# A change to a kernel

A Trainium2 kernel in raw Bass. Each change is traced through the code before it is run; then its result is given, and at the end why.

## The inputs

From the reference program:

~~~python
D_MODEL = 1024
BATCH = 1
SEQ = 1024
DEPTH = 1
NORM_EPS = 1e-6
RWKV_HEAD = 64
RWKV_HEADS = 8
RWKV_DIM = RWKV_HEADS * RWKV_HEAD
DECAY_LORA = 64
ICLR_LORA = 64
GATE_LORA = 160
GN_EPS = 64e-5
MLA_HEADS = 8
Q_LORA = 256
KV_LORA = 128
NOPE_DIM = 64
ROPE_DIM = 32
V_DIM = 64
ROPE_THETA = 10000.0
Q_BLOCK = 128
D_FF = 4 * D_MODEL
RWKV_SIZES = (RWKV_DIM, RWKV_DIM, RWKV_DIM, DECAY_LORA, ICLR_LORA, GATE_LORA)
RWKV_COLS = 3 * RWKV_DIM + DECAY_LORA + ICLR_LORA + GATE_LORA
IN_SIZES = (RWKV_COLS, Q_LORA, KV_LORA, ROPE_DIM, D_MODEL, D_MODEL)
IN_COLS = RWKV_COLS + Q_LORA + KV_LORA + ROPE_DIM + 2 * D_MODEL
kernel_name = 'hybrid_rwkv7_mla_gated_block'
_drawn_inputs = setup_inputs
def setup_inputs(seed: int = 0) -> dict:
    key = jax.random.key(seed)
    ks = jax.random.split(key, 32)
    f32 = jnp.float32
    L = DEPTH
    def nrm(k, shape, scale):
        return jax.random.normal(k, shape, f32) * scale
    def gain(k, shape):
        return 1.0 + 0.05 * jax.random.normal(k, shape, f32)
    return {
        'x': jax.random.normal(ks[0], (BATCH, SEQ, D_MODEL), f32),
        'positions': jnp.broadcast_to(jnp.arange(SEQ, dtype=jnp.int32)[None, :], (BATCH, SEQ)),
        'norm_mix': gain(ks[1], (L, D_MODEL)),
        'w_in': nrm(ks[2], (L, D_MODEL, IN_COLS), D_MODEL ** -0.5),
        'mu_shift': jax.random.uniform(ks[3], (L, RWKV_COLS), f32, 0.0, 1.0),
        'w0': jax.random.uniform(ks[4], (L, RWKV_DIM), f32, -6.0, 1.0),
        'w_up': nrm(ks[5], (L, DECAY_LORA, RWKV_DIM), 0.5 * DECAY_LORA ** -0.5),
        'a0': nrm(ks[6], (L, RWKV_DIM), 0.5),
        'a_up': nrm(ks[7], (L, ICLR_LORA, RWKV_DIM), 0.5 * ICLR_LORA ** -0.5),
        'g_up': nrm(ks[8], (L, GATE_LORA, RWKV_DIM), GATE_LORA ** -0.5),
        'k_k': 0.85 + 0.05 * jax.random.normal(ks[9], (L, RWKV_DIM), f32),
        'k_a': gain(ks[10], (L, RWKV_DIM)),
        'r_k': nrm(ks[11], (L, RWKV_HEADS, RWKV_HEAD), 0.1),
        'ln_w': gain(ks[12], (L, RWKV_DIM)),
        'ln_b': nrm(ks[13], (L, RWKV_DIM), 0.02),
        'w_o_rwkv': nrm(ks[14], (L, RWKV_DIM, D_MODEL), RWKV_DIM ** -0.5),
        'q_norm': gain(ks[15], (L, Q_LORA)),
        'w_uq': nrm(ks[16], (L, Q_LORA, MLA_HEADS * (NOPE_DIM + ROPE_DIM)), Q_LORA ** -0.5),
        'kv_norm': gain(ks[17], (L, KV_LORA)),
        'w_ukv': nrm(ks[18], (L, KV_LORA, MLA_HEADS * (NOPE_DIM + V_DIM)), KV_LORA ** -0.5),
        'w_o_mla': nrm(ks[19], (L, MLA_HEADS * V_DIM, D_MODEL), (MLA_HEADS * V_DIM) ** -0.5),
        'w_out': nrm(ks[20], (L, D_MODEL, D_MODEL), D_MODEL ** -0.5),
        'norm_ffn': gain(ks[21], (L, D_MODEL)),
        'w_ff_up': nrm(ks[22], (L, D_MODEL, D_FF), D_MODEL ** -0.5),
        'w_ff_down': nrm(ks[23], (L, D_FF, D_MODEL), D_FF ** -0.5),
        'norm_final': gain(ks[24], (D_MODEL,)),
    }
def setup_inputs(seed=0):
    import zlib
    import numpy as np
    out = dict(_drawn_inputs(seed))
    spreads = {}
    factors = {'w_up': 7.22,
     'k_k': 29.616,
     'k_a': 3.076,
     'ln_w': 17.054,
     'ln_b': 40.959,
     'q_norm': 8.0,
     'kv_norm': 8.0,
     'norm_ffn': 3.563,
     'r_k': 3.512}
    for name, (base, spread) in spreads.items():
        noise = np.random.default_rng([zlib.crc32(name.encode()), seed]).standard_normal(out[name].shape)
        drawn = base * np.exp(spread * noise) if base else spread * noise
        out[name] = jnp.asarray(drawn.astype(out[name].dtype))
    for name, factor in factors.items():
        out[name] = (out[name] * factor).astype(out[name].dtype)
    return out
~~~

## The kernel

This version passes the check below. Parts that the changes do not touch are left out, as marked.

~~~python
import numpy as np
import concourse.bass as bass
from concourse import mybir
from contextlib import ExitStack
F32, F32R, I32 = mybir.dt.float32, mybir.dt.float32r, mybir.dt.int32
ALU = mybir.AluOpType
ACT = mybir.ActivationFunctionType
AXX = mybir.AxisListType.X
P = 128
T, D, FF = 1024, 1024, 4096
NT, KD, NF = T // P, D // P, FF // P
HALF = 512
# ... lines 13 to 24 left out
NC = T // CH
BL = 32
NG = FF // (2 * P)
GC = 2 * D // P
# ... lines 29 to 42 left out
WINDOWS = [("z", 12), ("z", 0), ("z", 4), ("z", 8), ("z", 13), ("z", 1), ("z", 5), ("z", 9), ("z", 14),
           ("z", 2), ("z", 6), ("z", 10), ("g", 2), ("z", 3), ("z", 7), ("z", 11)] + [("g", q) for q in range(3, GC) if q != KD]
NW = len(WINDOWS)
# ... lines 46 to 76 left out
        self.sem, self.base, self.n = sem, 0, 0
# ... lines 78 to 87 left out
class Again:
    def __init__(self, sem, start):
        self.sem, self.start = sem, start
    def __call__(self, n):
        return self.sem, self.start + n
# ... lines 93 to 100 left out
UP_AT = {wp: n for n, wp in enumerate(UP_ORDER)}
# ... lines 102 to 104 left out
for _n, _wp in enumerate(UP_ORDER):
# ... lines 106 to 111 left out
ADDED = {cg: n + 1 for n, cg in enumerate(add_order())}
# ... lines 113 to 121 left out
def down_loads(s):
    return sum(1 + sum(at is not None for at in DOWN[t // NS][1:3]) for t in range(s % 2, s + 1, 2))
def down_sums(s):
    return sum(DOWN[t // NS][1] is not None for t in range(s + 1))
# ... lines 126 to 129 left out
def program(nc, a, out):
    ctx = ExitStack()
    top = {}
    def place(at_kb, *tensors):
        with ExitStack() as here:
            if at_kb:
                here.enter_context(nc.sbuf_tensor(f"gap{len(top)}", [P, int(at_kb * KB)], F32))
            got = [here.enter_context(nc.sbuf_tensor(n, s, t)) for n, s, t in tensors]
        used = at_kb + sum(int(np.prod(s[1:])) for _, s, _ in tensors) / KB
        top[tensors[0][0]] = used
        assert used <= 207, (tensors[0][0], used)
        return got
    def sem(name):
        return ctx.enter_context(nc.semaphore(name))
    with ctx:
# ... lines 145 to 152 left out
        uT = place(11, ("uT_hi", [P, KD, T], F32R), ("uT_lo", [P, KD, T], F32R))
        xt, xjunk = place(75, ("xt", [P, NT, D], F32), ("xjunk", [P, D], F32))
# ... lines 155 to 157 left out
        cT = place(163, ("cT_hi", [P, 3, T], F32R), ("cT_lo", [P, 3, T], F32R))
# ... lines 159 to 163 left out
        uq_hi, uq_lo, ukv_hi, ukv_lo = place(
            75, ("uq_hi", [P, 2, T], F32R), ("uq_lo", [P, 2, T], F32R),
            ("ukv_hi", [P, 2, NH * NOPE], F32R), ("ukv_lo", [P, 2, NH * NOPE], F32R))
        ew_raw, ew_hi, ew_lo, ez, cosn, sinn = place(
            99, ("ew_raw", [P, KD, P], F32), ("ew_hi", [P, KD, P], F32R), ("ew_lo", [P, KD, P], F32R), ("ez", [P, T], F32),
            ("cosn", [P, NT, NH, 16], F32), ("sinn", [P, NT, NH // 2, 2, 16], F32))
        rp_cos, rp_sin, qr = place(187, ("rp_cos", [P, HALF], F32), ("rp_sin", [P, HALF], F32), ("qr", [P, 2, HALF], F32))
        cosT, sinT = place(197, ("cosT", [P, T], F32), ("sinT", [P, T], F32))
        qT, kT = place(99, ("qT", [P, NH, T], F32), ("kT", [P, NH, T], F32))
        vm, pexp = place(75, ("vm", [P, NT, NH * VD], F32), ("pexp", [P, 2, T], F32))
        pT, = place(163, ("pT", [P, 4, NT, P], F32))
        oT, = place(187, ("oT", [P, 4, T], F32))
        fw_raw, fw_hi = place(179, ("fw_raw", [P, KD, P], F32), ("fw_hi", [P, KD, P], F32R))
        fz, fw_lo = place(179, ("fz", [P, T], F32)) + place(203, ("fw_lo", [P, KD, P], F32R))
        rT = vrow
        rb, = place(155, ("rb", [P, 4, T], F32))
        w_hi, w_lo, w_raw = place(75, ("w_hi", [P, 2, KD, P], F32R), ("w_lo", [P, 2, KD, P], F32R), ("w_raw", [P, 2, KD, P], F32))
        zbuf, = place(99, ("zbuf", [P, 2, T + 1], F32))
        zdif, zw, iclr, kk, rn, cum, einv, edec, ar, zk, bT = place(
            107.25, ("zdif", [P, T], F32), ("zw", [P, T], F32), ("iclr", [P, T], F32), ("kk", [P, T], F32),
            ("rn", [P, T], F32), ("cum", [P, T], F32), ("einv", [P, T], F32), ("edec", [P, NC, CH + 1], F32),
            ("ar", [P, RC, 2, T], F32), ("zk", [P, RC, T], F32), ("bT", [P, RC, T], F32))
# ... lines 186 to 189 left out
                                  ("zt", [P, BL, BL], F32))
        tt, zl, xg = place(107.25, ("tt", [P, NT * NH, CH], F32), ("zl", [P, NT * NH, BL], F32), ("xg", [P, NT * NH, BL], F32))
        (mq_even, mq_odd, yc, ysq, lnw, lnb, nat, taw, tat, statebd, state, stmp, usb, wv) = place(
            11, ("mq_even", [P, 3, RC, 3, CH], F32), ("mq_odd", [P, 3, RC, 3, CH], F32), ("yc", [P, 3, RD], F32), ("ysq", [P, RD], F32),
            ("lnw", [P, RD], F32), ("lnb", [P, RD], F32), ("nat", [P, 3, RC, 4, P], F32),
            ("taw", [P, 2, RD], F32), ("tat", [P, 2, 2, RC, CH], F32),
            ("statebd", [P, 4, RC, P], F32), ("state", [P, 2, RC, RH], F32), ("stmp", [P, RC, RH], F32),
            ("usb", [P, 2, RD], F32), ("wv", [P, 2, 256], F32))
        vT, = place(91, ("vT", [P, NT, RC, P], F32))
        assert top["mq_even"] <= 91 and top["tt"] <= 139.3125 and top["zdif"] == 203.3125
        mq = (mq_even, mq_odd)
        cm3 = cmask[:, 0, 0:3 * CH]
        yin = place(11, ("yin_hi", [P, RC, T], F32R), ("yin_lo", [P, RC, T], F32R))
        oin = place(171.3125, ("oin_hi", [P, RC, T], F32R), ("oin_lo", [P, RC, T], F32R))
        gT, oraw = place(144, ("gT", [P, RC, T], F32)) + place(123.25, ("oraw", [P, RC, T], F32))
        wo_raw, wo_hi, wo_lo = place(107, ("wo_raw", [P, 2, 2, RC, P], F32), ("wo_hi", [P, 2, 2, RC, P], F32R),
                                     ("wo_lo", [P, 2, 2, RC, P], F32R))
        mg = place(75, ("mg_hi", [P, KD, T], F32R)) + place(131, ("mg_lo", [P, KD, T], F32R))
        sgate0, mtmp = place(43, ("sgate0", [P, 2, T], F32), ("mtmp", [P, 2, HALF], F32))
# ... lines 209 to 216 stand in the diff
        nfb, = place(3, ("nfb", [P, D], F32))
        b11r, b21r, t2r = place(107, ("b11r", [P, 4, HALF], F32), ("b21r", [P, 4, HALF], F32), ("t2r", [P, 4, HALF], F32))
        hT = mg
        t0, t1 = slice(0, HALF), slice(HALF, T)
        t2 = place(163, ("t2_hi", [P, 4, HALF], F32R), ("t2_lo", [P, 4, HALF], F32R))
        t3h, t3l, t4h, t4l = place(11, ("t3_hi", [P, 4, HALF], F32R), ("t3_lo", [P, 4, HALF], F32R),
                                   ("t4_hi", [P, 4, HALF], F32R), ("t4_lo", [P, 4, HALF], F32R))
        t3, t4 = (t3h, t3l), (t4h, t4l)
        moving = {"A11": [x[:, 0:4, t0] for x in hT], "A12": [x[:, 4:8, t0] for x in hT], "S1": [x[:, 0:4, t1] for x in hT],
                  "S4": [x[:, 4:8, t1] for x in hT], "S2": [x[:] for x in t2], "S3": [x[:] for x in t3], "A22": [x[:] for x in t4]}
        up_a = place(203, ("up_a0", [P, KD, P], F32)) + place(7, ("up_a1", [P, KD, P], F32))
        up_b0, up_b1, sum1, sum2, sum3, sum4 = place(
            43, ("up_b0", [P, KD, P], F32), ("up_b1", [P, KD, P], F32), ("sum1", [P, 4, P], F32), ("sum2", [P, 4, P], F32),
            ("sum3", [P, 4, P], F32), ("sum4", [P, 4, P], F32))
        up_b = (up_b0, up_b1)
        wsum = {"S1": sum1, "S2": sum2, "S3": sum3, "S4": sum4}
        split = {}
        for w, at in (("A11", 179), ("A22", 183), ("A12", 59), ("S3", 63), ("S2", 67), ("S1", 187), ("S4", 191)):
            split[w] = place(at, (f"{w}_hi", [P, 4, P], F32R), (f"{w}_lo", [P, 4, P], F32R))
# ... lines 236 to 242 left out
        raw0, raw1 = place(75, ("down_raw0", [P, KD, T], F32)) + place(131, ("down_raw1", [P, KD, T], F32))
# ... lines 244 to 253 left out
        z_raw = [place(at, (f"z_raw{n}", [P, 2, HALF], F32))[0] for n, at in enumerate((107, 111, 119, 123))]
        hjunk2, = place(115, ("hjunk2", [P, D], F32))
        nfin, = place(3, ("nfin", [P, D], F32))
        h_dram = nc.dram_tensor("h_spill", [NT, P, D], F32)
# ... lines 258 to 262 left out
        v_dram = nc.dram_tensor("v_spill", [RC, P, T], F32)
        g_dram = nc.dram_tensor("g_spill", [P, 2, T], F32)
        r_dram = nc.dram_tensor("r_spill", [NT, NH, P], F32)
        o_dram = nc.dram_tensor("o_spill", [P, 4, T], F32)
        gate_dram = nc.dram_tensor("gate_spill", [2 * KD, P, T], F32)
        ps = [ctx.enter_context(nc.psum_tensor(f"bank{i}", [P, 512], F32)) for i in range(8)]
        s_x = [sem(f"tile_or_slot_loaded{i}") for i in range(NT)]
# ... lines 270 to 318 left out
        s_wh = sem("w_hi_done")
        s_wl = sem("w_lo_done")
# ... lines 321 to 353 left out
        s_ln = sem("ln_loaded")
# ... lines 355 to 387 left out
        s_or = sem("o_reloaded")
        s_yg = sem("yg_product")
        s_po = sem("branches_projected")
        s_mt = sem("merged_sum")
        s_mgh = sem("merged_hi_done")
        s_mgl = sem("merged_lo_done")
        s_hx = sem("x_reloaded")
        s_hm = sem("h_product")
        s_h = sem("h_added")
        s_nf = sem("norm_ffn_then_norm_final_loaded")
        s_f = sem("up_products")
        s_fr = sem("f_relu")
        s_fe = sem("f_squared")
        s_c1 = sem("first_product_copied")
        s_add = sem("f_blocks_added")
        s_xc = sem("f_sums")
        s_acc = sem("down_added")
        s_fin = sem("rows_finished")
        s_fir = sem("final_inverse_roots")
        s_out = sem("out_stored")
        s_hst = Again(s_spo, 16)
        s_raw = Again(s_mx, 64)
        s_ts = Again(s_sc, 64)
        s_tp = Again(s_rsum, 2)
        s_ua = [Again(s_x[6 + b], 16) for b in range(2)]
        s_ub = [Again(s_w[b], 224) for b in range(2)]
        s_ws = Again(s_ex, 96)
        s_uph, s_upl = Again(s_uh, 3 + KD), Again(s_ul, 3 + KD)
# ... lines 416 to 421 stand in the diff
        s_hl = Again(s_v, 128)
        s_hT, s_hTh, s_hTl = Again(s_tr, 2 * KD), Again(s_hi, 2 * KD), Again(s_lo, 2 * KD)
        dch, ach, pch = Chain(sem("dve_chain")), Chain(sem("act_chain")), Chain(sem("pool_chain"))
        x_d = a["x"][0].rearrange("(i p) d -> i p d", p=P)
        win = a["w_in"][0].rearrange("(k p) n -> p k n", p=P)
        def of_half(x, g):
            return x.rearrange("p (w i) -> p w i", w=2)[:, :, 4 * g:4 * g + 4]
        def c_bank(g, c):
            return ((0, 1, 2), (3, 0, 1))[g][c]
        def uq_parts(dst, src):
            heads = src.rearrange("p (h q) -> p h q", q=QH)
            rope = dst[:, 0:2 * 2 * P].rearrange("p (g w h d) -> p g w h d", g=2, w=2, d=ROPE)
            by_group = heads.rearrange("p (g h) q -> p g h q", g=2)
            half = ROPE // 2
            return [(rope[:, :, 0], by_group[:, :, :, NOPE:QH]),
                    (rope[:, :, 1, :, 0:half], by_group[:, :, :, NOPE + half:QH]),
                    (rope[:, :, 1, :, half:ROPE], by_group[:, :, :, NOPE:NOPE + half]),
                    (dst[:, 2 * 2 * P:].rearrange("p (h c) -> p h c", c=NOPE), heads[:, :, 0:NOPE])]
        def y_bank(i):
# ... lines 441 to 449 left out
        with nc.Block() as block:
            @block.sync
            def _(sp):
                sp.dma_start(posi[0:NT, :], a["positions"][0].rearrange("(i p) -> i p", p=P)).then_inc(s_pos, 16)
                for i in range(NT):
                    sp.dma_start(xt[:, i, :], x_d[i]).then_inc(s_x[i], 16)
# ... lines 456 to 464 left out
                def store_chunk(w):
                    kind, n = WINDOWS[w]
                    if kind == "g":
                        sp.wait_ge(s_ze, 2 * w + 2)
                        sp.dma_start(gate_dram[n], zbuf[:, w % 2, 1:T + 1]).then_inc(s_gs[w % 2], 16)
                    elif n >= NRC - 2:
                        sp.wait_ge(s_zs, n - (NRC - 2) + 2)
                        sp.dma_start(g_dram[:, n - (NRC - 2), :], zdif[:]).then_inc(s_spg, 16)
                    elif 2 * RC <= n < 3 * RC:
# ... lines 474 to 485 left out
                sp.dma_start(kT[NOPE:QH, 1:NH, :], kT[NOPE:QH, 0:1, :].to_broadcast([ROPE, NH - 1, T])).then_inc(s_rd, 16)
# ... lines 487 to 502 left out
                for w in range(NW + 1):
                    if w + 2 < NW:
                        sp.wait_ge(s_wl, w + 1)
# ... lines 506 to 548 left out
                    if w == NW - 1:
                        sp.wait_ge(s_wl, NW)
                        sp.wait_ge(s_spv, 16 * RC)
                        load_v(0, NT // 2)
                sp.wait_ge(s_pj, 2 * NW)
                sp.dma_start(lnw[:], a["ln_w"][0:1, :].partition_broadcast(P)).then_inc(s_ln, 16)
                sp.dma_start(lnb[:], a["ln_b"][0:1, :].partition_broadcast(P)).then_inc(s_ln, 16)
                sp.wait_ge(s_gs[0], 16 * stored_gates(NW - 1 - (NW - 1) % 2))
                sp.wait_ge(s_gs[1], 16 * stored_gates(NW - 1 - NW % 2))
                load_v(NT // 2, NT)
                wo_d = [a[n][0].rearrange("(k p) n -> p k n", p=P) for n in ("w_o_rwkv", "w_o_mla")]
                def load_wo(n, b):
                    for w in range(2):
                        sp.dma_start(wo_raw[:, b, w], wo_d[w][:, :, bass.ds(n * P, P)]).then_inc(s_x[0 + b], 16)
                def load_gates(n, b):
                    for w in range(2):
                        sp.dma_start(sgate[b][:, w, :], gate_dram[bass.ds(n + w * KD, 1)].rearrange("o p t -> p (o t)")).then_inc(s_x[2 + b], 16)
                sp.wait_ge(s_iba, 2 * RC)
                sp.wait_ge(s_ibd, 2 * RC)
                sp.dma_start(oraw[:], o_dram[:]).then_inc(s_or, 16)
                sp.wait_ge(s_tam, NT)
                sp.dma_start(gup0[:], a["g_up"][0][0:P, :]).then_inc(s_gup, 16)
                sp.wait_ge(s_twm, 2 * NT)
                sp.dma_start(gup1[0:LORA_G - P, :], a["g_up"][0][P:LORA_G, :]).then_inc(s_gup, 16)
                for b in range(2):
                    load_wo(b, b)
                sp.wait_ge(s_ym, NT - 2)
                sp.wait_ge(s_bv, NT - 2)
                sp.wait_ge(s_spg, 32)
                sp.dma_start(sg2[:], g_dram[:]).then_inc(s_gup, 16)
                sp.wait_ge(s_ym, NT)
                sp.wait_ge(s_bv, NT)
                for b in range(2):
                    load_gates(b, b)
                with sp.Fori(1, KD // 2) as j:
                    for b in range(2):
                        sp.wait_ge(s_ul, 3 + 2 * j + (b - 1))
                        load_wo(2 * j + b, b)
                        sp.wait_ge(s_mt, 4 * j + (2 * b - 2))
# ... lines 588 to 603 stand in the diff
                def load_a(g):
                    if g >= 2:
                        sp.wait_ge(*s_ws(4 * (g - 1)))
                    sp.dma_start(up_a[g % 2][:], up_d[:, :, 2 * g * P:(2 * g + 1) * P]).then_inc(s_ua[g % 2].sem, 16)
                def load_b(g):
                    if g >= 2:
                        sp.wait_ge(*s_upl(UP_AT["A22", g - 2] + 1))
                    sp.dma_start(up_b[g % 2][:], up_d[:, :, (2 * g + 1) * P:(2 * g + 2) * P]).then_inc(s_ub[g % 2].sem, 16)
                def store_h(i):
                    sp.wait_ge(s_h, 2 * i + 2)
                    if i:
                        sp.wait_ge(*s_hst(16 * i))
                    sp.dma_start(h_dram[i], hacc[:, i, :]).then_inc(s_hst.sem, 16)
                def store_sum(i, g):
                    sp.wait_ge(*(s_xc, 5 * g + (6, 1, 2, 5, 7).index(i) + 1))
                    sp.dma_start(f_dram[i - 1, g], fsum[i][:]).then_inc(s_kept[i].sem, 16)
                def store_f11(g):
                    sp.wait_ge(s_fe, g + 1 if g < 2 else 4 * g - 2)
                    if g:
# ... lines 623 to 627 left out
                def load_step(s):
# ... lines 629 to 639 left out
                    if src_b is not None:
                        sp.dma_start(yb_raw[b], dn_d[:, src_b[0], g:g + 2, src_b[1] * HALF:(src_b[1] + 1) * HALF]).then_inc(s_ld[b].sem, 16)
                    if src_a is not None:
# ... lines 643 to 650 left out
                sp.wait_ge(s_hm, 2 * NT)
# ... lines 652 to 678 left out
                for s in range(4, ND):
                    load_step(s)
                    if 4 <= s < 4 + NT:
                        if s == 8:
                            sp.wait_ge(*s_hl(16 * 4))
                        sp.dma_start(hacc[:, s - 4, :], h_dram[s - 4]).then_inc(s_hl.sem, 16)
# ... lines 685 to 688 left out
                for i in range(NT):
                    for h in range(2 if i == NT - 1 else 1):
                        sl = slice(h * HALF, (h + 1) * HALF) if i == NT - 1 else slice(0, D)
                        sp.wait_ge(s_fin, i + h + 1)
                        sp.dma_start(out_d[i][:, sl], hacc[:, i, sl]).then_inc(s_out, 16)
                sp.wait_ge(s_out, 16 * (NT + 1))
            @block.gpsimd
            def _(pool):
# ... lines 697 to 716 left out
                for w, sign in enumerate((-1.0, 1.0)):
# ... lines 718 to 746 left out
                for r in (0, CH):
                    for w, kind in enumerate((1, 0, 1)):
# ... lines 749 to 762 left out
                pool.wait_ge(s_pj, 2 * NW)
# ... lines 764 to 766 left out
                pool.wait_ge(s_ln, 32)
# ... lines 768 to 820 left out
            def _(act):
                act.wait_ge(s_vec, 1)
                n = 0
                for name, rows, w in VROWS:
# ... lines 825 to 827 left out
                    elif name == "mu_tail":
                        src = a["mu_shift"][0:1, RWKV_COLS - w:RWKV_COLS]
                    elif name == "r_k":
# ... lines 831 to 836 left out
                for g in range(2):
                    for i in range(4 * g, 4 * g + 4):
                        act.wait_ge(s_x[i], 16)
# ... lines 840 to 912 left out
                for n, (kind, g, j) in enumerate(OUTS):
# ... lines 914 to 917 left out
                    elif kind == "v" and j % 2 == 0:
# ... lines 919 to 951 left out
                def round_w(w):
# ... lines 953 to 955 left out
                    nc.scalar.activation(w_hi[:, w % 2], w_raw[:, w % 2], ACT.Copy).then_inc(s_wh, 1)
# ... lines 957 to 1026 left out
                for w in range(NW + 1):
                    if w == NW:
# ... lines 1029 to 1032 left out
                    if w + 1 < NW:
# ... lines 1034 to 1049 left out
                act.wait_ge(s_gs[0], 16 * stored_gates(NW - 1 - (NW - 1) % 2))
                act.wait_ge(s_gs[1], 16 * stored_gates(NW - 1 - NW % 2))
# ... lines 1052 to 1067 left out
                def tat_evac(i):
                    act.wait_ge(s_tam, i + 1)
                    for m, src in enumerate((ps[4][:, 0:256], ps[6][:, 256:512])):
# ... lines 1071 to 1103 left out
                def o_high(c):
                    act.wait_ge(s_or, 16)
# ... lines 1106 to 1112 left out
                def round_wo(b, loads, po):
                    act.wait_ge(s_x[0 + b], 16 + loads)
                    if po is not None:
                        act.wait_ge(s_po, po)
                    nc.scalar.activation(wo_hi[:, b], wo_raw[:, b], ACT.Copy).then_inc(s_uh, 1)
                def merged_hi(n, m0):
                    for g in range(2):
                        act.wait_ge(s_mt, m0 + (g + 1))
                        act.wait_ge(s_ctl, 6 + RC)
                        nc.scalar.activation(mg[0][:, bass.ds(n, 1), g * HALF:(g + 1) * HALF], mtmp[:, g, :], ACT.Copy).then_inc(s_mgh, 1)
# ... lines 1123 to 1134 left out
                g_evac(2)
                round_wo(1, 32, None)
                for n in range(3, 6):
                    g_evac(n)
                evac_y(NT - 2)
                for n in range(6, 2 * RC):
                    g_evac(n)
                evac_y(NT - 1)
                for c in range(RC):
                    act.wait_ge(s_yg, c + 1)
                    nc.scalar.activation(yin[0][:, c, :].rearrange("p (i t) -> p i t", t=P), vT[:, :, c, :], ACT.Copy).then_inc(s_cth, 1)
                act.wait_ge(s_x[2 + 1], 16 + 32)
                nc.scalar.activation(sgate[1][:, 0, :], sgate[1][:, 0, :], ACT.Sigmoid).then_inc(s_zs, 1)
                merged_hi(0, 0)
                round_wo(0, 64, 2)
                merged_hi(1, 2)
                with act.Fori(1, KD // 2 - 1) as j:
                    round_wo(1, 32 * j + 32, 4 * j)
                    merged_hi(2 * j, 4 * j)
# ... lines 1154 to 1164 stand in the diff
                        act.wait_ge(*s_hT(2 * (i - 2) + 2))
                    if i >= 6:
                        act.wait_ge(*s_hTl(8 + 3 * (i - 6) + 1))
                    nc.scalar.activation(hn[:, i % 2, :], hacc[:, i, :], ACT.Square, accum_out=small[:, i:i + 1]).then_inc(s_ss, 1)
                def root_h(i):
                    act.wait_ge(s_ss, NT + i + 1)
                    nc.scalar.activation(small[:, 16 + i:17 + i], small[:, i:i + 1], ACT.Sqrt, bias=small[:, 250:251],
                                         scale=1.0 / D).then_inc(s_rt, 1)
                def rows_high(i):
                    if i < 4:
                        sl = slice(i * P, (i + 1) * P)
                        for w, raw in ((0, b11r), (1, b21r)):
                            act.wait_ge(*s_hT(2 * i + w + 1))
                            src = kt(ps[tr_bank(i, w)][:])
                            nc.scalar.activation(hT[0][:, 4 * w:4 * w + 4, sl], src, ACT.Copy).then_inc(s_hTh.sem, 1)
                            nc.scalar.activation(raw[:, :, sl], src, ACT.Copy).then_inc(s_raw.sem, 1)
                    else:
                        j = i - 4
                        sl, row = slice(j * P, (j + 1) * P), slice(i * P, (i + 1) * P)
# ... lines 1184 to 1195 left out
                def round_up(n):
# ... lines 1197 to 1200 left out
                    elif w in wsum:
# ... lines 1202 to 1208 left out
                    elif n < 7:
                        act.wait_ge(s_hm, 2 * NT)
# ... lines 1211 to 1237 left out
                def round_step(s):
# ... lines 1239 to 1242 left out
                    elif s == 1:
# ... lines 1244 to 1253 left out
                    if DOWN[q][3] is not None:
# ... lines 1255 to 1260 left out
                def final_square(n, i, adds, h0=0, h1=2):
# ... lines 1262 to 1265 left out
                    nc.scalar.activation(hjunk2[:, sl], hacc[:, i, sl], ACT.Square, accum_out=small[:, 32 + n:33 + n]).then_inc(s_ss, 1)
                def final_root(n, i):
# ... lines 1268 to 1271 left out
                    nc.scalar.activation(small[:, 72 + n:73 + n], small[:, 32 + n:33 + n], ACT.Sqrt, bias=bias, scale=1.0 / D).then_inc(s_rt, 1)
# ... lines 1273 to 1335 left out
            def _(dve):
# ... lines 1337 to 1357 left out
                def first_half_root():
                    dve.wait_ge(s_ss, 2 * NT + 5)
                    dch(dve, nc.vector.tensor_scalar(small[:, 104:105], small[:, 36:37], 1.0 / D, NORM_EPS, ALU.mult, ALU.add))
                    nc.vector.tensor_scalar(small[:, 105:106], small[:, 104:105], -0.5, None, ALU.mult).then_inc(s_fir, 1)
                    dve.wait_ge(s_fir, 1)
                def final(n, i):
# ... lines 1364 to 1366 left out
                    dch(dve, nc.vector.tensor_scalar(col(64), col(32), -0.5 / D, small[:, 105:106] if last else -0.5 * NORM_EPS,
# ... lines 1368 to 1373 left out
                    for h in range(2 if last else 1):
                        sl = slice(h * HALF, (h + 1) * HALF) if last else slice(0, D)
                        nc.vector.scalar_tensor_tensor(hacc[:, i, sl], hacc[:, i, sl], col(56 - 8), nfin[:, sl], ALU.mult, ALU.mult).then_inc(s_fin, 1)
                dve.wait_ge(s_vt, 2)
                nc.vector.tensor_copy(vcol[:, 0:NV], ps[7][:, 0:NV]).then_inc(s_vcol, 1)
                def mean_x(g):
                    dve.wait_ge(s_ss, 4 * (g + 1))
                    nc.vector.tensor_scalar(small[:, 8 + 4 * g:12 + 4 * g], small[:, 4 * g:4 * g + 4], 1.0 / D, NORM_EPS, ALU.mult,
# ... lines 1382 to 1450 left out
                for n, (kind, g, j) in enumerate(OUTS):
# ... lines 1452 to 1459 left out
                    elif kind == "rot":
                        nc.vector.tensor_tensor(rp_sin[:], bank[:], sinT[:, sl], ALU.mult).then_inc(s_qd, 1)
                    elif kind == "v":
# ... lines 1463 to 1521 left out
                def rest_w(w):
                    dve.wait_ge(s_wh, w + 1)
                    nc.vector.tensor_tensor(w_lo[:, w % 2], w_raw[:, w % 2], w_hi[:, w % 2].bitcast(F32),
                                            ALU.subtract).then_inc(s_wl, 1)
                def shift(w):
# ... lines 1527 to 1536 left out
                    dch(dve, nc.vector.tensor_tensor(zdif[:], zbuf[:, slot, 0:T], zbuf[:, slot, 1:T + 1], ALU.subtract))
                    nc.vector.scalar_tensor_tensor(to, zdif[:], vcol[:, VAT["mu"] + n:VAT["mu"] + n + 1],
                                                   zbuf[:, slot, 1:T + 1], ALU.mult, ALU.add).then_inc(s_sh, 1)
# ... lines 1540 to 1614 left out
                for w in range(NW + 1):
# ... lines 1616 to 1622 left out
                    if w + 1 < NW:
# ... lines 1624 to 1644 left out
                    if w == NW:
# ... lines 1646 to 1696 left out
                dve.wait_ge(s_gs[0], 16 * stored_gates(NW - 1 - (NW - 1) % 2))
                dve.wait_ge(s_gs[1], 16 * stored_gates(NW - 1 - NW % 2))
# ... lines 1699 to 1728 left out
                def y_low(c):
                    dve.wait_ge(s_cth, 6 + c + 1)
                    nc.vector.tensor_tensor(yin[1][:, c, :].rearrange("p (i t) -> p i t", t=P), vT[:, :, c, :],
                                            yin[0][:, c, :].bitcast(F32).rearrange("p (i t) -> p i t", t=P), ALU.subtract).then_inc(s_ctl, 1)
                y_center(NT - 2)
                o_low(0)
                y_var(NT - 2)
                y_center(NT - 1)
                y_scale(NT - 2)
                y_var(NT - 1)
                o_low(1)
                y_scale(NT - 1)
                o_low(2)
                o_low(3)
                rest_wo(0, 1)
                rest_wo(1, 2)
                dve.wait_ge(s_yt, NT)
                y_gated(0)
                for c in range(1, RC):
# ... lines 1748 to 1754 stand in the diff
                        if isinstance(n, int) and n == 1:
                            dve.wait_ge(s_zs, 4)
                        if g == 0:
                            dve.wait_ge(s_x[2 + b], 16 + loads)
                        banks = 4 * b + 2 * g
# ... lines 1760 to 1791 stand in the diff
                    dve.wait_ge(s_ss, NT + i + 1)
                    dch(dve, nc.vector.tensor_scalar(col(8), col(0), -0.5 / D, -0.5 * NORM_EPS, ALU.mult, ALU.add))
                    dve.wait_ge(s_rt, 4 + i + 1)
                    dch(dve, nc.vector.reciprocal(col(24), col(16)))
                    dch(dve, nc.vector.tensor_tensor(col(232), col(24), col(24), ALU.mult))
                    dch(dve, nc.vector.tensor_tensor(col(232), col(232), col(8), ALU.mult))
                    dch(dve, nc.vector.scalar_tensor_tensor(col(24), col(232), 1.5, col(24), ALU.add, ALU.mult))
                    dve.wait_ge(s_nf, 16)
                    nc.vector.scalar_tensor_tensor(hn[:, i % 2, :], hacc[:, i, :], col(24), nfb[:], ALU.mult, ALU.mult).then_inc(s_xn, 1)
                def rows_low(i):
                    sl = slice(i * P, (i + 1) * P)
                    for w, raw in ((0, b11r), (1, b21r)):
                        dve.wait_ge(*s_hTh(2 * i + w + 1))
                        dve.wait_ge(*s_raw(2 * i + w + 1))
                        nc.vector.tensor_tensor(hT[1][:, 4 * w:4 * w + 4, sl], raw[:, :, sl],
                                                hT[0][:, 4 * w:4 * w + 4, sl].bitcast(F32), ALU.subtract).then_inc(s_hTl.sem, 1)
                def rows_sums(i):
                    j = i - 4
# ... lines 1810 to 1837 left out
                def weight_sum(w, g):
# ... lines 1839 to 1844 left out
                    elif w == "S2":
                        dve.wait_ge(*s_ws(4 * g + 1))
                        in0, in1, op = sum1[:], ua[:, 0:4, :], ALU.subtract
                    elif w == "S3":
# ... lines 1849 to 1901 left out
                def rest_step(s):
                    q, b = s // NS, s % 2
                    op = DOWN[q][3]
                    if op is not None:
# ... lines 1906 to 1931 left out
                def down_add(q, t):
                    n = down_adds(q - 1) + t * len(DOWN[q][4])
                    for rows, cols, sign in DOWN[q][4]:
                        h = hacc[:, 4 * rows + t, cols * HALF:(cols + 1) * HALF]
# ... lines 1936 to 1938 left out
                for i in range(NT):
                    if i < NT - 1:
# ... lines 1941 to 1945 left out
                        elif i > 4:
# ... lines 1947 to 2050 left out
            def _(pe):
# ... lines 2052 to 2066 left out
                def project_c(i):
# ... lines 2068 to 2070 left out
                    for k in range(KD):
# ... lines 2072 to 2074 left out
                        for m, (st, mv) in enumerate(((uT[0], wc_hi), (uT[1], wc_hi), (uT[0], wc_lo))):
                            ins = nc.tensor.matmul(ps[4 + i % 2][:, 0:CC], st[:, k, tok], mv[:, k, :],
# ... lines 2077 to 2085 left out
                def transpose_c(g):
                    pe.wait_ge(s_cn, 4 * (g + 1))
                    for c in range(3):
                        if g == 0:
                            pe.wait_ge(s_qd, c + 1)
                        elif c:
# ... lines 2092 to 2098 left out
                def first_gate(g):
                    pe.wait_ge(s_wcl, KD + 1)
                    for k in range(KD):
                        for m, (st, mv) in enumerate(((ew_hi, uT[0]), (ew_lo, uT[0]), (ew_hi, uT[1]))):
                            ins = nc.tensor.matmul(ps[6 + g][:], st[:, k, :], mv[:, k, g * HALF:(g + 1) * HALF],
# ... lines 2104 to 2112 left out
                def project(n):
# ... lines 2114 to 2118 left out
                    elif n in (1, 2):
                        pe.wait_ge(s_ce, NT + n)
                    elif n in (3, 4):
                        pe.wait_ge(s_kr, n - 1)
                    pe.wait_ge(s_ctl, 3 if g == 0 and n < 5 else 4 if n == 5 else 5 if n == 6 else 6)
                    if kind == "v":
                        tok = slice(j * P, (j + 1) * P)
                        terms = [(st[:, 2, tok], mv[:, 1, :]) for st, mv in ((cT[0], ukv_hi), (cT[1], ukv_hi), (cT[0], ukv_lo))]
                    elif kind == "k":
                        pe.wait_ge(s_ul, 3)
                        terms = [(st[:, 0, j * P:(j + 1) * P], mv[:, 2, g * HALF:(g + 1) * HALF])
                                 for st, mv in ((ukv_hi, cT[0]), (ukv_lo, cT[0]), (ukv_hi, cT[1]))]
                    else:
                        pe.wait_ge(s_ul, 2)
                        col = {"x": 2 * j * P, "rot": (2 * j + 1) * P, "q": (4 + j) * P}[kind]
                        terms = [(st[:, k, col:col + P], mv[:, k, g * HALF:(g + 1) * HALF]) for k in range(2)
                                 for st, mv in ((uq_hi, cT[0]), (uq_lo, cT[0]), (uq_hi, cT[1]))]
                    for m, (st, mv) in enumerate(terms):
                        ins = nc.tensor.matmul(bank[:], st, mv, start=(m == 0), stop=(m == len(terms) - 1))
# ... lines 2138 to 2199 left out
                def fill(bank, g, j0, j1):
                    for j in range(j0, j1):
                        k = j // 3
                        st, mv = ((fw_hi, uT[0]), (fw_lo, uT[0]), (fw_hi, uT[1]))[j % 3]
                        ins = nc.tensor.matmul(ps[bank][:], st[:, k, :], mv[:, k, g * HALF:(g + 1) * HALF],
# ... lines 2205 to 2211 left out
                for u in range(NT * NH):
                    if u + 1 < NT * NH:
                        scores(u + 1)
                    if u >= 2:
# ... lines 2216 to 2219 left out
                        elif blocks > 1:
# ... lines 2221 to 2238 left out
                def half_chunk(w, g):
                    slot = w % 2
                    if g == 0:
                        pe.wait_ge(s_wl, w + 1)
                    if w >= 2:
                        pe.wait_ge(s_ze, 2 * (w - 2) + g + 1)
                    elif w == 1:
                        pe.wait_ge(s_ce, NT + 4 + g + 1)
                    for k in range(KD):
                        for m, (st, mv) in enumerate(((w_hi, uT[0]), (w_lo, uT[0]), (w_hi, uT[1]))):
                            ins = nc.tensor.matmul(ps[2 * slot + g][:], st[:, slot, k, :], mv[:, k, g * HALF:(g + 1) * HALF],
# ... lines 2250 to 2311 left out
                for w in range(NW):
# ... lines 2313 to 2324 left out
                    if w == NW - 1:
# ... lines 2326 to 2329 left out
                def naturals(i, c):
# ... lines 2331 to 2335 left out
                    for w, src in enumerate((ar[:, c, 0, tok], bT[:, c, tok], zk[:, c, tok], vT[:, i, c, :])):
# ... lines 2337 to 2458 left out
                pe.wait_ge(s_ze, 2 * NW)
# ... lines 2460 to 2515 left out
                def branch(b, g, w, first=False):
                    src, sl = (yin, oin)[w], slice(g * HALF, (g + 1) * HALF)
                    for k in range(RC):
                        if first:
                            pe.wait_ge(s_ctl, 6 + k + 1)
                        for m, (st, mv_) in enumerate(((wo_hi, src[0]), (wo_lo, src[0]), (wo_hi, src[1]))):
                            ins = nc.tensor.matmul(ps[4 * b + 2 * g + w][:], st[:, b, w, k, :], mv_[:, k, sl],
                                                   start=(k == 0 and m == 0), stop=(k == RC - 1 and m == 2))
                    return ins
                def branches(b, wol, mt):
                    pe.wait_ge(s_ul, 3 + wol)
                    for g in range(2):
                        pe.wait_ge(s_mt, mt + (g + 1))
                        branch(b, g, 1)
                        branch(b, g, 0).then_inc(s_po, 1)
                pe.wait_ge(s_wcl, KD + 3 + RC)
                pe.wait_ge(s_yc, NT)
                for b in range(2):
                    pe.wait_ge(s_ul, 3 + b + 1)
                    for g in range(2):
                        if b == 0:
                            pe.wait_ge(s_ge, 5 + g)
                        elif g == 0:
                            pe.wait_ge(s_ge, 2 * RC)
                        branch(b, g, 1)
                    if b == 0:
                        transpose_y(NT - 1)
                pe.wait_ge(s_yt, NT)
                for b in range(2):
                    for g in range(2):
                        branch(b, g, 0, b == g == 0).then_inc(s_po, 1)
                with pe.Fori(1, KD // 2) as j:
                    branches(0, 2 * j + 1, 4 * j - 4)
                    branches(1, 2 * j + 2, 4 * j - 2)
                def transpose_h(i):
                    pe.wait_ge(s_xn, NT + i + 1)
                    if 2 <= i < 6:
                        pe.wait_ge(*s_raw(2 * (i - 2) + 2))
                        pe.wait_ge(*s_hTl(2 * (i - 2) + 2))
                    elif i >= 6:
                        pe.wait_ge(*s_hTl(8 + 3 * (i - 6) + 3))
                    for w in range(2):
                        for k in range(4):
# ... lines 2559 to 2577 stand in the diff
                    if n >= 4:
                        pe.wait_ge(s_h, n - 3)
                    for k in range(KD):
                        if n == 2 * NT - 1 and k == KD // 2:
                            transpose_h(NT - 2)
                        ins = out_slice(n, k)
                    ins.then_inc(s_hm, 1)
                def product(w, n, bank, place=None):
                    hi, lo = split[place or w]
                    pe.wait_ge(*s_upl(n + 1))
                    for k in range(4):
                        for m, (st, mv_) in enumerate(((hi, moving[w][0]), (lo, moving[w][0]), (hi, moving[w][1]))):
                            ins = nc.tensor.matmul(ps[bank][:], st[:, k, :], mv_[:, k, :], start=(k == 0 and m == 0), stop=(k == 3 and m == 2))
                    ins.then_inc(s_f, 1)
                def pair(g, par, n, first, more):
                    if more:
                        pe.wait_ge(s_c1, g)
                        product("A11", n, (par + 1) % 2)
                        n = n + 1
# ... lines 2597 to 2640 left out
                def step(q, b, splits, done, start, stop, tiles):
                    pe.wait_ge(*s_dl(splits))
                    for t in tiles:
                        for w in range(2):
                            x = [p[b][:, w, t * P:(t + 1) * P] for p in (x_hi, x_lo)]
                            y = [p[:, done + w, :] for p in ylast] if len(tiles) == 3 else [p[b][:, w, :] for p in (y_hi, y_lo)]
                            for m, (st, mv_) in enumerate(((x[0], y[0]), (x[1], y[0]), (x[0], y[1]))):
                                ins = nc.tensor.matmul(ps[4 * (q % 2) + t][:], st, mv_, start=(start and w == 0 and m == 0),
                                                       stop=(stop and w == 1 and m == 2))
                    ins.then_inc(s_dp.sem, 1)
                for q in range(len(DOWN) - 1):
                    if q == 0:
                        pe.wait_ge(s_add, ADDED["Y", NG - 1])
                    elif q == 1:
# ... lines 2655 to 2670 left out
                for g in range(NG):
                    x = [p[:, g // 4, (g % 4) * P:(g % 4 + 1) * P] for p in xlast]
                    y = [p[:, g, :] for p in ylast]
                    for m, (st, mv_) in enumerate(((x[0], y[0]), (x[1], y[0]), (x[0], y[1]))):
                        ins = nc.tensor.matmul(ps[3][:], st, mv_, start=(g == 0 and m == 0), stop=(g == NG - 1 and m == 2))
                ins.then_inc(s_dp.sem, 1)
_INS = ['x', 'positions', 'norm_mix', 'w_in', 'mu_shift', 'w0', 'w_up', 'a0', 'a_up', 'g_up', 'k_k', 'k_a', 'r_k', 'ln_w',
        'ln_b', 'w_o_rwkv', 'q_norm', 'w_uq', 'kv_norm', 'w_ukv', 'w_o_mla', 'w_out', 'norm_ffn', 'w_ff_up', 'w_ff_down',
        'norm_final']
def kernel(**inputs):
# ... lines 2681 to 2688 left out
    out = nc.dram_tensor("out_0", (1, T, D), F32, kind="ExternalOutput").ap()
# ... lines 2690 to 2692 left out
~~~

## The check

Each version is built for the chip and then run in the instruction-level simulator with its race detector on. The run must end, and the outputs must be finite and agree with the reference within bounds. A version can fail by a data race, a semaphore race, a deadlock, NaN or inf, wrong values, a read of memory that it has not written, or a refusal by the build. The simulator fills memory that was never written with NaN and refuses most reads of bytes that still belong to an earlier tile.

## Change 1, to the kernel above

~~~diff
--- before.py
+++ after.py
@@ -209,8 +209,11 @@
         sg2, sgate1 = place(57, ("sg2", [P, 2, T], F32), ("sgate1", [P, 2, T], F32))
         sgate = (sgate0, sgate1)
         gup0, gup1 = place(203.3125, ("gup0", [P, RD], F32)) + place(88, ("gup1", [P, RD], F32))
-        wout = place(11, ("wout_hi", [P, KD, D], F32R), ("wout_lo", [P, KD, D], F32R))
-        wout_raw, = place(107, ("wout_raw", [P, 6, D], F32))
+        wout, = place(11, ("wout", [P, 2 * KD, D], F32R))
+        wout_hi = [wout[:, n, :] for n in (11, 1, 2, 3, 4, 5, 6, 7)]
+        wout_lo = [wout[:, n, :] for n in (12, 9, 10, 8, 0, 13, 14, 15)]
+        wout_raw0, wout_raw2 = place(107, ("wout_raw0", [P, 6, D], F32)) + place(163, ("wout_raw2", [P, 2, D], F32))
+        wout_raw = [wout_raw0[:, k, :] for k in range(2)] + [wout_raw2[:, k, :] for k in range(2)] + [wout_raw0[:, k, :] for k in range(2, 6)]
         wout_sem = [(4, 32), (5, 32)] + [(i, 16 + 16 * KD + 16) for i in range(4)] + [(4, 48), (5, 48)]
         hacc, = place(163, ("hacc", [P, NT, D], F32))
         hn, = place(195, ("hn", [P, 2, D], F32))
@@ -416,6 +419,7 @@
         s_kept = {1: Again(s_gs[0], 112), 2: Again(s_gs[1], 96), 3: Again(s_spv, 64), 4: Again(s_spg, 32), 5: Again(s_ls, 192),
                 6: Again(s_xst, 32), 7: Again(s_zz, 128)}
         s_ld = [Again(s_x[b], 160) for b in range(2)]
+        s_hx01 = (Again(s_or, 16), Again(s_ln, 32))
         s_ys = Again(s_pt, 96)
         s_dh, s_dl = Again(s_pe0, 64), Again(s_pv, 32)
         s_dp = Again(s_qp, 32)
@@ -588,16 +592,15 @@
                         load_gates(2 * j + b, b)
                 sp.wait_ge(s_ul, 3 + KD)
                 for k in range(KD):
-                    if k == 2:
+                    if k == 4:
                         sp.wait_ge(s_po, 2 * KD)
-                    if k == 4:
-                        sp.wait_ge(s_mt, 2 * KD)
                     if k >= 6:
                         sp.wait_ge(s_wl, NW + k - 5)
-                    sp.dma_start(wout_raw[:, k % 6, :], a["w_out"][0][k * P:(k + 1) * P, :]).then_inc(s_x[wout_sem[k][0]], 16)
-                sp.wait_ge(s_mgl, 2 * KD)
+                    sp.dma_start(wout_raw[k], a["w_out"][0][k * P:(k + 1) * P, :]).then_inc(s_x[wout_sem[k][0]], 16)
                 for i in range(NT):
-                    sp.dma_start(hacc[:, i, :], x_d[i]).then_inc(s_hx, 16)
+                    if i < 2:
+                        sp.wait_ge(s_wl, NW + 2 + i + 1)
+                    sp.dma_start(hacc[:, i, :], x_d[i]).then_inc(s_hx01[i].sem if i < 2 else s_hx, 16)
                 sp.dma_start(nfb[:], a["norm_ffn"][0].rearrange("(o n) -> o n", o=1).partition_broadcast(P)).then_inc(s_nf, 16)
                 up_d = a["w_ff_up"][0].rearrange("(k p) n -> p k n", p=P)
                 dn_d = a["w_ff_down"][0].rearrange("(g w p) n -> p w g n", p=P, w=2)
@@ -1154,11 +1157,20 @@
                     round_wo(0, 32 * j + 64, 4 * j + 2)
                     merged_hi(2 * j + 1, 4 * j + 2)
                 round_wo(1, 16 * KD, 2 * (KD - 2))
+                def round_out(k):
+                    act.wait_ge(s_x[wout_sem[k][0]], wout_sem[k][1])
+                    nc.scalar.activation(wout_hi[k], wout_raw[k], ACT.Copy).then_inc(s_wh, 1)
                 merged_hi(KD - 2, 2 * (KD - 2))
-                merged_hi(KD - 1, 2 * (KD - 1))
-                for k in range(KD):
-                    act.wait_ge(s_x[wout_sem[k][0]], wout_sem[k][1])
-                    nc.scalar.activation(wout[0][:, k, :], wout_raw[:, k % 6, :], ACT.Copy).then_inc(s_wh, 1)
+                round_out(0)
+                act.wait_ge(s_mt, 2 * KD - 1)
+                nc.scalar.activation(mg[0][:, KD - 1, 0:HALF], mtmp[:, 0, :], ACT.Copy).then_inc(s_mgh, 1)
+                act.wait_ge(s_po, 2 * KD)
+                round_out(1)
+                round_out(2)
+                act.wait_ge(s_mt, 2 * KD)
+                nc.scalar.activation(mg[0][:, KD - 1, HALF:T], mtmp[:, 1, :], ACT.Copy).then_inc(s_mgh, 1)
+                for k in range(3, KD):
+                    round_out(k)
                 def square_h(i):
                     act.wait_ge(s_h, 2 * i + 2)
                     if i >= 2:
@@ -1748,7 +1760,10 @@
                     y_gated(c)
                     y_low(c - 1)
                 y_low(RC - 1)
-                def merge(n, b, loads, m0, lo_prev):
+                def rest_out(k):
+                    dve.wait_ge(s_wh, NW + k + 1)
+                    nc.vector.tensor_tensor(wout_lo[k], wout_raw[k], wout_hi[k].bitcast(F32), ALU.subtract).then_inc(s_wl, 1)
+                def merge(n, b, loads, m0, between=None):
                     for g in range(2):
                         sl = slice(g * HALF, (g + 1) * HALF)
                         dve.wait_ge(s_po, m0 + (g + 1))
@@ -1760,32 +1775,37 @@
                         dch(dve, nc.vector.tensor_tensor(mtmp[:, g, :], ps[banks][:], sgate[b][:, 0, sl], ALU.mult))
                         dch(dve, nc.vector.tensor_tensor(sgate[b][:, 1, sl], ps[banks + 1][:], sgate[b][:, 1, sl], ALU.mult))
                         nc.vector.tensor_tensor(mtmp[:, g, :], mtmp[:, g, :], sgate[b][:, 1, sl], ALU.add).then_inc(s_mt, 1)
+                        if between is not None and g == 1:
+                            rest_out(between)
                         dve.wait_ge(s_mt, m0 + (g + 1))
                         dve.wait_ge(s_mgh, m0 + (g + 1))
                         nc.vector.tensor_tensor(mg[1][:, bass.ds(n, 1), sl].squeeze(1), mtmp[:, g, :],
                                                 mg[0][:, bass.ds(n, 1), sl].squeeze(1).bitcast(F32), ALU.subtract).then_inc(s_mgl, 1)
-                merge(0, 0, 32, 0, None)
+                merge(0, 0, 32, 0)
                 rest_wo(0, 3)
-                merge(1, 1, 32, 2, None)
+                merge(1, 1, 32, 2)
                 with dve.Fori(1, KD // 2 - 1) as j:
                     dch.enter(j - 1, 8)
                     rest_wo(1, 2 * j + 2)
-                    merge(2 * j, 0, 32 * j + 32, 4 * j, None)
+                    merge(2 * j, 0, 32 * j + 32, 4 * j)
                     rest_wo(0, 2 * j + 3)
-                    merge(2 * j + 1, 1, 32 * j + 32, 4 * j + 2, None)
+                    merge(2 * j + 1, 1, 32 * j + 32, 4 * j + 2)
                 dch.leave(KD // 2 - 2)
                 rest_wo(1, KD)
-                merge(KD - 2, 0, 16 * KD, 2 * (KD - 2), None)
-                merge(KD - 1, 1, 16 * KD, 2 * (KD - 1), None)
+                merge(KD - 2, 0, 16 * KD, 2 * (KD - 2))
+                dve.wait_ge(s_mgl, 2 * (KD - 1))
+                rest_out(0)
+                merge(KD - 1, 1, 16 * KD, 2 * (KD - 1), 1)
                 dve.wait_ge(s_mgl, 2 * KD)
-                for k in range(KD):
-                    dve.wait_ge(s_wh, NW + k + 1)
-                    nc.vector.tensor_tensor(wout[1][:, k, :], wout_raw[:, k % 6, :], wout[0][:, k, :].bitcast(F32),
-                                            ALU.subtract).then_inc(s_wl, 1)
-                dve.wait_ge(s_hx, 16 * NT)
+                for k in range(2, KD):
+                    rest_out(k)
                 def add_h(n):
                     sl = slice((n % 2) * HALF, (n % 2 + 1) * HALF)
                     dve.wait_ge(s_hm, n + 1)
+                    if n < 4 and n % 2 == 0:
+                        dve.wait_ge(*s_hx01[n // 2](16))
+                    elif n == 4:
+                        dve.wait_ge(s_hx, 16 * (NT - 2))
                     nc.vector.tensor_tensor(hacc[:, n // 2, sl], hacc[:, n // 2, sl], ps[n % 4][:], ALU.add).then_inc(s_h, 1)
                 def norm_h(i):
                     col = lambda c: small[:, c + i:c + i + 1]
@@ -2559,19 +2579,27 @@
                             ins = nc.tensor.transpose(ps[tr_bank(i, w)][:, k * P:(k + 1) * P],
                                                       hn[:, i % 2, (4 * w + k) * P:(4 * w + k + 1) * P], ident[:])
                         ins.then_inc(s_hT.sem, 1)
-                def out_slice(n, k):
+                def out_slice(n, k, parts=(0, 1, 2)):
                     i, sl = n // 2, slice((n % 2) * HALF, (n % 2 + 1) * HALF)
-                    for m, (st, mv_) in enumerate(((mg[0], wout[0]), (mg[1], wout[0]), (mg[0], wout[1]))):
-                        ins = nc.tensor.matmul(ps[n % 4][:], st[:, k, i * P:(i + 1) * P], mv_[:, k, sl],
+                    for m in parts:
+                        st, mv_ = ((mg[0], wout_hi), (mg[1], wout_hi), (mg[0], wout_lo))[m]
+                        ins = nc.tensor.matmul(ps[n % 4][:], st[:, k, i * P:(i + 1) * P], mv_[k][:, sl],
                                                start=(k == 0 and m == 0), stop=(k == KD - 1 and m == 2))
                     return ins
-                pe.wait_ge(s_mgl, 2 * KD)
-                for k in range(KD):
-                    pe.wait_ge(s_wl, NW + k + 1)
-                    for n in range(2):
-                        ins = out_slice(n, k)
+                pe.wait_ge(s_mgl, 2 * (KD - 1))
+                for k in range(KD + 1):
+                    if k < KD:
+                        pe.wait_ge(s_wh, NW + k + 1)
                         if k == KD - 1:
-                            ins.then_inc(s_hm, 1)
+                            pe.wait_ge(s_mgl, 2 * KD)
+                        for n in range(2):
+                            out_slice(n, k, (0, 1))
+                    if k:
+                        pe.wait_ge(s_wl, NW + k)
+                        for n in range(2):
+                            ins = out_slice(n, k - 1, (2,))
+                            if k == KD:
+                                ins.then_inc(s_hm, 1)
                 for n in range(2, 2 * NT):
                     if n >= 4 and n % 2 == 0:
                         transpose_h(n // 2 - 2)
~~~

### Trace

1. The hunks in order.
 - Layout: `wout` becomes one [P,16,1024] tensor at 11 KiB with permuted 4 KiB chunks. `wout_raw` splits into `wout_raw0` (107 to 131) and `wout_raw2` (163 to 171).
 - `s_hx01` reuses `s_or` from 16 and `s_ln` from 32.
 - SP: the `s_po` wait moves from k=2 to k=4, the `s_mt` and `s_mgl` waits go, and `hacc` loads 0 and 1 get `s_wl` waits.
 - ACT: `round_out` calls are interleaved with the last `merged_hi` halves.
 - DVE: `rest_out` calls sit around and inside the last `merge`, and `add_h` takes the x waits.
 - PE: the first two output slices are reordered into hi parts and lagging lo parts, on banks 0 and 1.

2. Chunk map. Chunk c lies at 11+4c.
 - hi uses 11,1..7, and lo uses 12,9,10,8,0,13,14,15. All 16 are distinct.
 - hi0 is 55..59, hi1..hi7 are 15..43.
 - lo0 is 59..63, lo1 47..51, lo2 51..55, lo3 43..47, lo4 11..15, lo5..lo7 63..75.
 - Older owners are `yin` 11..43, `sgate0` 43..51, `mtmp` 51..55, `sg2` 57..65, `sgate1` 65..73.

3. ACT writes. Does `round_out(0)` hit live bytes? 55..59 touches only the old `sg2`, consumed by the g stage long before `merged_hi(KD-2)`. `round_out(1)` and later write `yin` bytes; `act.wait_ge(s_po, 2 * KD)` comes first, so all branch matmuls have read `yin`. The skill page on TensorE states that matmuls complete in program order, so that count covers them all. Closed.

4. DVE writes. `rest_out(0)` writes old `sg2` bytes. `rest_out(1)` writes 47..51, which is `sgate0[:, 1]`, last used by `merge(6)`; `dve.wait_ge(s_mgl, 2 * (KD - 1))` stands before. `rest_out(2)` writes `mtmp` after `dve.wait_ge(s_mgl, 2 * KD)`, and the ACT reads of `mtmp` precede that through `s_mgh`. lo3 and lo5..lo7 also come after merge 7, and lo4 follows `s_wh`, hence `s_po` 16. Closed.

5. Is there a cycle among ACT, DVE and SP?
 - `rest_out(0)` needs `s_wh` NW+1, from `round_out(0)`, which needs load 0, and that follows `s_ul` 11.
 - `merge(7)` g=0 needs `s_mgh` 15, given after `s_mt` 15.
 - After `s_mt` 16, DVE waits for `round_out(1)`, which needs only load 1 and `s_po` 16.
 - `s_mgh` 16 then needs `round_out(2)`, whose load 2 has no late wait.
 - Loads 6 and 7 need `rest_out(0)` and `rest_out(1)`. No cycle.

6. Raw loads as data. Loads 0 and 1 go over `wo_raw` after `s_ul` 3+KD. Loads 4 and 5 go over `wo_hi` 115..123 and loads 6 and 7 over `wo_lo` 123..131, after `s_po` 16. Loads 2 and 3 go to 163..171, below `oin` at 171.3125 and at the end of `mg_lo` (163). Some older users of that range, such as `ar`, are in left-out lines, but PE is past them by then. `hacc[0]` and `hacc[1]` replace those bytes after `s_wl` NW+3 and NW+4, and those are `rest_out(2)` and `rest_out(3)`. `hacc[2..7]` cover `oin`, free after `s_po` 16. Closed on the printed lines.

7. PE. `pe.wait_ge(s_mgl, 2 * (KD - 1))` = 14 covers `mg` rows 0..6 and DVE's reads of banks 0..3 in `merge(6)`. k=7 waits for `s_mgl` 16. Trips:
 - k=0: m=0 with start, m=1.
 - k=3: `s_wh` NW+4, hi parts of 3, then `s_wl` NW+3 and the lo part of 2.
 - k=8: only the lo part of 7, with stop and the `s_hm` increment.
 Start comes first and stop last on each bank, and `merge(7)` reads only banks 4..7. Closed.

8. `s_x` counts of the raw loads. Loads 0 and 6 share `s_x[4]`; load 6 is issued after `s_wl` NW+1, after the wait at 32 was met. Loads 1 and 7 share `s_x[5]` likewise through NW+2. Loads 2 and 3 use `s_x[0]` and `s_x[1]`: the last `wo` wait at 144 is met before `s_uh`, then `s_ul` 11, which SP awaits. Closed.

9. Loads 4 and 5 use `s_x[2]` and `s_x[3]`, shared with `load_gates`. Per slot: 16 from `xt`, then four pairs of 16-count loads, which makes 144. DVE's wait for n=6 is `dve.wait_ge(s_x[2 + b], 16 + loads)` with loads 128, so `s_x[2]` ≥ 144; for n=7 it is `s_x[3]` ≥ 144. Question: does anything make load 4 start only after 144 has been reached by gate loads alone?
 - Before the change, `if k == 4: sp.wait_ge(s_mt, 2 * KD)` did: `s_mt` 16 comes after both waits on DVE. That line is removed.
 - What remains is `s_ul` 11 and `s_po` 16.
 - `s_ul` 11 is `rest_wo(1, KD)`, which DVE runs before `merge(KD - 2, ...)`, so before the `s_x[2]` wait.
 - `s_po` 16 is the last branch of n=7. With j=3, `branches(0, 7, 8)` waits for `s_mt` 9 and 10, and `branches(1, 8, 10)` waits for 11 and 12. Those are merges 4 and 5. No edge from merge 6 or 7 reaches PE there.

10. Could queue order supply the edge? The gate loads of n=6 and n=7 are issued earlier by SP (after `s_mt` 10 and 12), so they start first. The Trainium skill's DMA page says that completion is not FIFO per issuing engine, and that two DMAs in flight on one semaphore let a wait be met by the wrong increments. With `s_x[2]` at 112, one gate load (16) plus load 4 (16) would give 144, if load 4 could be in flight while the other gate load is still out. DVE would then read `sgate[0]` early. The same would hold for `s_x[3]` with load 5, under the same condition. Whether another printed wait closes this was not traced.

11. Load 6 onward does not matter here, since loads 4 and 5 come before its `s_wl` wait.

12. `s_hx01`: `s_or` goes from 16 to 32 and `s_ln` from 32 to 48, each with one added load and one wait at the new total. The older waits at 16 and 32 lie many phases earlier; the pool side of `s_ln` is partly left out. `s_hx` now counts 6 loads, waited for at 96. No fault on the printed lines.

13. Weighing. Data placement, banks and waits for the early split work hold up. The one open point is that loads 4 and 5 of `w_out` increment `s_x[2]` and `s_x[3]` without an order after DVE's waits for 144 in merges 6 and 7. If such an increment is unordered, it is so on every schedule. The forecast is a semaphore race on `s_x[2]`, then `s_x[3]`.

Verdict before the run: it fails with a semaphore race (chance of passing: 10 in 100).

### Result

The version passed the check. It also gave the right result on a Trainium2 chip.

## Why change 1 passed

A near version failed with a semaphore race:

~~~text
SemaphoreRace: DVE (I-5930) waits for semaphore $106 tile_or_slot_loaded6 >= 32, which can be met by SP (I-353) (incremented it to 32) and also by SP (I-363) (incremented it to 48): on hardware the wait may pass after either.
~~~

From that version to this one:

~~~diff
--- before.py
+++ after.py
@@ -420,4 +420,5 @@
                 6: Again(s_xst, 32), 7: Again(s_zz, 128)}
         s_ld = [Again(s_x[b], 160) for b in range(2)]
+        s_hx01 = (Again(s_or, 16), Again(s_ln, 32))
         s_ys = Again(s_pt, 96)
         s_dh, s_dl = Again(s_pe0, 64), Again(s_pv, 32)
@@ -600,5 +601,5 @@
                     if i < 2:
                         sp.wait_ge(s_wl, NW + 2 + i + 1)
-                    sp.dma_start(hacc[:, i, :], x_d[i]).then_inc(s_x[6 + i] if i < 2 else s_hx, 16)
+                    sp.dma_start(hacc[:, i, :], x_d[i]).then_inc(s_hx01[i].sem if i < 2 else s_hx, 16)
                 sp.dma_start(nfb[:], a["norm_ffn"][0].rearrange("(o n) -> o n", o=1).partition_broadcast(P)).then_inc(s_nf, 16)
                 up_d = a["w_ff_up"][0].rearrange("(k p) n -> p k n", p=P)
@@ -1803,5 +1804,5 @@
                     dve.wait_ge(s_hm, n + 1)
                     if n < 4 and n % 2 == 0:
-                        dve.wait_ge(s_x[6 + n // 2], 32)
+                        dve.wait_ge(*s_hx01[n // 2](16))
                     elif n == 4:
                         dve.wait_ge(s_hx, 16 * (NT - 2))
~~~

The easiest place to break is the semaphore of the first two x rows, which `add_h` now waits for separately. `s_hx01 = (Again(s_or, 16), Again(s_ln, 32))` holds it. `s_or` goes from 16 to 32 and `s_ln` from 32 to 48, each by one load, and no later printed load increments either.

The near version put these loads on `s_x[6 + i]`. `s_ua` is `Again(s_x[6 + b], 16)`, and `load_a` for g below 2 waits for nothing. After `xt` left 16, the row load reached 32 and likely the first `up_a` load 48. That matches the message: a DVE wait for `tile_or_slot_loaded6 >= 32` met by I-353 or I-363. I-5930 is likely the wait in `add_h`; a wait on `s_ua` for 32 would also fit.

The deciding rule, that an increment which a wait did not count must not be able to meet it in place of those that it counted (order after the wait or after the counted increments rules that out), lies behind the message; the DMA page backs it, since completion is not FIFO. Buffers hold on the printed lines as steps 2 to 7 found, apart from one wrong extent in step 3. Why the checker reported nothing on `s_x[2]` and `s_x[3]` is not shown by any run.

The trace in hindsight. Step 13 went wrong, resting on steps 9 and 10. Their counts are right: 16 + 4·32 = 144, and no printed edge puts load 4 or 5 after the waits for 144. But an edge that was not found was taken as missing (chance of passing 10 in 100).

The timing was not traced. `branches(1, ...)` for n=7 needs `s_ul` 11, which `rest_wo(1, KD)` gives just before `merge(KD - 2, ...)`. DVE therefore reaches its `s_x[2]` wait, needing only `s_po` 13, while PE still owes n=7's 48 matmuls; load 4 needs `s_po` 16. For `s_x[3]`, `merge(KD - 1, ...)` needs `s_po` 15, also before 16, but DVE reaches that wait only after all of `merge(KD - 2, ...)` and `rest_out(0)`, so its margin is not settled by the counts. Such margins are not ordering, and the one right chip result does not make them so.

Step 12 checked the true risk correctly but briefly; in this version the row loads do not touch `s_x[6]`. Step 3 has a small slip: `sg2` is 57..65, so the part of `wout_hi[0]` at 55..57 lies outside it, over older tensors that the step did not name.

To carry over. When a load is given a reused semaphore, list every later increment of it, as `s_ua` on `s_x[6]` here, and check that each is ordered after the wait or after the increments that the wait counts. Where an edge seems missing, also trace whether the engine that waits, or the one that issues the second increment, is already behind the counted increments through another load's full count before forecasting a report as certain.
